# A change to a kernel

A Trainium2 kernel in raw Bass. Each change is traced through the code before it is run; then its result is given, and at the end why.

## The inputs

From the reference program:

~~~python
D_MODEL = 1024
BATCH = 1
SEQ = 256
DEPTH = 2
CTX_LEN = 256
GRID_W = 64
N_Q_HEADS = 8
N_KV_HEADS = 2
HEAD_DIM = 64
Q_PER_KV = N_Q_HEADS // N_KV_HEADS
ATTN_WIDTH = N_Q_HEADS * HEAD_DIM
KV_WIDTH = N_KV_HEADS * HEAD_DIM
WINDOW = 128
BLOCK = 128
ROPE_BASE = 10000.0
POOL_GROUPS = 4
POOL_GROUP_DIM = 64
POOL_WIDTH = POOL_GROUPS * POOL_GROUP_DIM
POOL_WINDOWS = (2, 4, 8, 16)
FOURIER_GROUPS = 4
FOURIER_GROUP_DIM = 64
FOURIER_WIDTH = FOURIER_GROUPS * FOURIER_GROUP_DIM
N_BRANCHES = 3
IN_SPLITS = (KV_WIDTH, 2 * KV_WIDTH, 2 * KV_WIDTH + ATTN_WIDTH,
             2 * KV_WIDTH + ATTN_WIDTH + POOL_WIDTH,
             2 * KV_WIDTH + ATTN_WIDTH + POOL_WIDTH + FOURIER_WIDTH)
IN_WIDTH = 2 * KV_WIDTH + ATTN_WIDTH + POOL_WIDTH + FOURIER_WIDTH + N_BRANCHES * D_MODEL
D_FF = 2816
CONV_WIDTH = 3
N_MOD = 6
EPS = 1e-6
NEG_INF = -1e30
HEAD_DIM_2 = D_MODEL // 16
SB_HEADS = 6
ML_HEADS = 6
SG_GROUPS = 4
SB_WIDTH = SB_HEADS * HEAD_DIM_2
Q_BLOCK = 128
def setup_inputs(seed=0):
    out = dict(first_inputs(seed))
    for name, value in second_inputs(seed + 1).items():
        if name != "x":
            out[name + "_2"] = value
    return out
def setup_inputs(seed=0):
    import zlib
    import numpy as np
    out = dict(_drawn_inputs(seed))
    spreads = {}
    factors = {'norm_mix': 6.584,
     'norm_ffn': 4.757,
     'attn_sink': 8.0,
     'pool_scale': 8.0,
     'sb_qn_g_2': 8.0,
     'sb_kn_g_2': 8.0,
     'ml_conv_b_2': 5.863,
     'ml_i_b_2': 64.0,
     'sg_vn_g_2': 8.0,
     'sg_b_2': 8.0,
     'out_g_2': 2.893,
     'norm2_g_2': 8.0}
    for name, (base, spread) in spreads.items():
        noise = np.random.default_rng([zlib.crc32(name.encode()), seed]).standard_normal(out[name].shape)
        drawn = base * np.exp(spread * noise) if base else spread * noise
        out[name] = __import__('jax').numpy.asarray(drawn.astype(out[name].dtype))
    for name, factor in factors.items():
        out[name] = (out[name] * factor).astype(out[name].dtype)
    return out
~~~

## The kernel

This version passes the check below. Parts that the changes do not touch are left out, as marked.

~~~python
from contextlib import ExitStack, contextmanager
import concourse.bass as bass
import numpy as np
from concourse import mybir
F32 = mybir.dt.float32
F32R = mybir.dt.float32r
U32 = mybir.dt.uint32
ALU = mybir.AluOpType
ACT = mybir.ActivationFunctionType
AX_X = mybir.AxisListType.X
P = 128
D = 1024
DC = D // P
DEPTH = 2
# ... lines 15 to 18 left out
MASKED = -1e30
# ... lines 20 to 27 left out
FC = FF // P
# ... lines 29 to 31 left out
QC = QW // P
# ... lines 33 to 43 left out
IN_TURN = (0, *range(1, 7), *range(11, 17), *range(21, 26))
PH, NK, TOPK = 8, 128, 16
HC = 2 * PH
# ... lines 47 to 50 left out
EARLY = 28
DENSE = 192
# ... lines 53 to 55 left out
RAW, SPLIT = 4, 2
# ... lines 57 to 87 left out
def stage(nc, *names, weights=None):
    sems, every = [], list(weights.loaded) if weights else []
    for name in names:
        sems.append(nc.alloc_semaphore(f"{name}_{nc.next_id()}"))
    with nc.Block(no_gpsimd_drain=True) as block:
        yield (block, *sems)
    for sem in SPENT:
        nc.release_semaphore(sem)
    SPENT[:] = every + sems
    for first, end in runs(sorted(sem.num for sem in SPENT)):
        nc.gpsimd.sem_clear(range(first, end))
# ... lines 99 to 110 left out
def tile(dram, n):
    return dram[bass.ds(n, 1)].rearrange("a p m -> p (a m)")
# ... lines 113 to 128 left out
def turns_ahead(eng, n, prepare, finish, first=False, unrolled=False, lead=None, given=False):
# ... lines 130 to 158 left out
    for _ in range(n):
        k.nc.tensor.matmul(k.ps[:, bank, 0:3 * P], k.const("ident"), k.const_sb[:, 0:3 * P], start=True, stop=True)
WEIGHT_SEMS = ("high_ready", "low_ready", "halves_used")
HALF = DC // 2
class Weights:
    def __init__(self, k, dram, base, n, width=D):
        self.nc, self.ring, self.split = k.nc, k.ring, k.split
        self.dram, self.base, self.n, self.width = dram, base, n, width
        self.loaded = [k.nc.alloc_semaphore(f"loaded_{k.nc.next_id()}") for _ in range(RAW)]
        self.begun, self.led, self.ahead, self.shift = 0, False, False, 0
        self.halves = [slice(0, width // 2), slice(width // 2, width)]
    def signals(self, high_ready, low_ready, halves_used):
        self.high_ready, self.low_ready, self.halves_used = high_ready, low_ready, halves_used
    def fetch(self, sp, i, s):
        sp.dma_start(self.ring[:, self.slot(s), 0:self.width], tile(self.dram, self.base + i * RAW + s)).then_inc(self.loaded[s], 16)
    def begin(self, sp, before=None, count=RAW):
        for s in range(self.begun, count):
            if before:
                sp.wait_ge(before.low_ready, (before.n - RAW + s + 1) * 2)
            self.fetch(sp, 0, s)
        self.begun = count
    def load(self, sp, ahead=None, rows=None, count=RAW):
# ... lines 181 to 197 left out
    def slot(self, s):
        return (s + self.shift) % RAW
    def half_slot(self, s):
        return (s + self.shift) % SPLIT
# ... lines 202 to 204 left out
        self.ahead, self.ahead_high, self.ahead_low = True, ahead_high, ahead_low
    def high_ahead(self, act, s, free=None):
        act.wait_ge(self.loaded[s], 16)
        for half, cols in enumerate(self.halves):
            if free:
                free(act, half)
            self.nc.scalar.activation(self.split[:, self.half_slot(s), 0, cols], self.ring[:, self.slot(s), cols], ACT.Copy).then_inc(self.ahead_high, 1)
    def low_ahead(self, eng, s, nth, ops=None):
        for half, cols in enumerate(self.halves):
# ... lines 214 to 225 left out
    def left(self, t):
        return lambda eng, half: eng.wait_ge(self.halves_used, (t + SPLIT) * 2 + half + 1)
    def high(self, act, i, s):
        if self.given(i, s):
            return
        act.wait_ge(self.loaded[s], i * 16 + 16)
        for half, cols in enumerate(self.halves):
            act.wait_ge(self.halves_used, (i * RAW + s) * 2 + half + 1)
            self.nc.scalar.activation(self.split[:, self.half_slot(s), 0, cols], self.ring[:, self.slot(s), cols],
                                      ACT.Copy).then_inc(self.high_ready, 1)
    def low(self, eng, i, s, ops=None):
        if self.given(i, s):
            return
        for half, cols in enumerate(self.halves):
            eng.wait_ge(self.high_ready, (i * RAW + s) * 2 + half + 1)
            (ops or self.nc.vector).tensor_tensor(
                self.split[:, self.half_slot(s), 1, cols], self.ring[:, self.slot(s), cols], self.split[:, self.half_slot(s), 0, cols].bitcast(F32),
                ALU.subtract).then_inc(self.low_ready, 1)
# ... lines 244 to 246 left out
        cols = self.halves[half]
# ... lines 248 to 254 left out
        cols = self.halves[half]
# ... lines 256 to 261 left out
    def used(self, i, s):
        return (i * RAW + s + 1 + SPLIT) * 2
# ... lines 264 to 268 left out
        for n, (first, end) in enumerate(sums):
# ... lines 270 to 276 left out
    def contract_native(self, pe, i, s, out, rhs):
        pe.wait_ge(self.loaded[s], i * 16 + 16)
        for c in range(DC):
            last = self.nc.tensor.matmul(out, self.ring[:, self.slot(s), c * P:(c + 1) * P], rhs(c), start=c == 0, stop=c == DC - 1)
        last.then_inc(self.halves_used, 2)
class ModRows:
    SEMS = ("row_loaded_0", "row_loaded_1", "row_loaded_2", "row_loaded_3", "row_added", "rows_summed", "rows_out", "row_columns",
            "rows_turned")
    def __init__(self, k, parts, places, sums, banks=(6, 7)):
# ... lines 286 to 294 left out
        self.loaded, self.added, self.summed = (loaded_0, loaded_1, loaded_2, loaded_3), added, summed
        self.rows_out, self.columns, self.turned = rows_out, columns, turned
    def load_tile(self, sp, t):
        l, part, _, c = self.tiles[t]
# ... lines 299 to 301 left out
    def begin(self, sp):
        for t in range(min(RAW, len(self.tiles))):
            self.load_tile(sp, t)
    def fetch(self, sp, place):
        for t in self.at.get(place, ()):
            if t >= RAW:
                self.load_tile(sp, t)
    def add(self, dve, place):
        for t in self.at.get(place, ()):
            l, part, buf, c = self.tiles[t]
            dve.wait_ge(self.loaded[t % RAW], 16 * (t // RAW) + 16)
            before = [p for p in self.parts[:t // DC] if p[2] == buf]
# ... lines 314 to 352 left out
        for n, (l, part, buf) in self.sums.get(place - 3, ()):
# ... lines 354 to 360 left out
class Norm:
# ... lines 362 to 367 left out
        first = behind.blocks if behind else 0
        self.total = k.ps[:, bank, first:first + self.blocks]
        self.root = k.rstd[:, 0:self.blocks]
        self.cols = [slice(s * SEQ, (s + 1) * SEQ) for s in range(self.streams)]
# ... lines 372 to 411 left out
    def slot(self, c):
        return self.work[:, c % self.work.shape[1], :]
# ... lines 414 to 419 left out
    def high(self, act, c):
        for s, t in enumerate(self.cols):
            h, high = self.slot(c)[:, t], self.k.hT[:, 0, c, t]
            act.wait_ge(self.scaled, c * self.streams + s + 1)
            if self.shift is None:
                self.nc.scalar.activation(high, h, ACT.Copy).then_inc(self.h_high, 1)
            else:
                self.nc.scalar.activation(high, h, ACT.Identity, bias=self.shift(c, s)).then_inc(self.h_high, 1)
    def low(self, dve, c):
        for s, t in enumerate(self.cols):
            h, high, low = self.slot(c)[:, t], self.k.hT[:, 0, c, t].bitcast(F32), self.k.hT[:, 1, c, t]
            dve.wait_ge(self.h_high, c * self.streams + s + 1)
            if self.shift is None:
                self.nc.vector.tensor_tensor(low, h, high, ALU.subtract).then_inc(self.h_low, 1)
            else:
                self.nc.vector.scalar_tensor_tensor(low, h, self.shift(c, s), high, ALU.add, ALU.subtract).then_inc(self.h_low, 1)
# ... lines 436 to 488 left out
def residual_stage(k, tokens, weights, chunks, src, gate, xT, ahead, norm, rows=None, also=None):
    nc, streams = k.nc, tokens // SEQ
    with stage(nc, *WEIGHT_SEMS, "chunk_high", "chunk_low", "summed", "added", *Norm.SUMS, "also_squared", "also_done", "ahead_high", "ahead_low",
# ... lines 492 to 507 left out
        def _(act):
            def split(i, s):
# ... lines 510 to 528 left out
        def _(dve):
            def split(i, s):
# ... lines 531 to 585 left out
    nc, parts, rows = k.nc, 2, 4
# ... lines 587 to 692 left out
        weights.led = True
# ... lines 694 to 762 left out
def natural_stage(k, weights, q_tokens, ahead, rows=None):
    nc, half = k.nc, NATURAL // 2
# ... lines 765 to 768 left out
    with stage(nc, *WEIGHT_SEMS, "summed", "copied", *(ModRows.SEMS if rows else ()), weights=weights) as (
# ... lines 770 to 802 left out
        def _(dve):
            def low(i, s):
                weights.low(dve, i, s)
                if rows:
                    rows.keep(dve, i * RAW + s)
# ... lines 808 to 813 left out
def attention_stage(k, q_tokens, reload=()):
# ... lines 815 to 819 left out
    with stage(nc, "scored", "masked", "max_ready", "exp_ready", "norm_step", "probs_ready", "turned",
# ... lines 821 to 833 left out
        def _(pe):
# ... lines 835 to 851 left out
            def weigh(u):
                b, _ = units[u]
                out, rows, _, _ = output(u)
                pe.wait_ge(probs_turned, u + 1)
                if u >= 4:
                    pe.wait_ge(kept, u - 3)
                first = first_key(b) // P
                for j in range(first, keys // P):
                    last = nc.tensor.matmul(out, k.natural[:, j, rows],
                                            k.probsT[:, u % 2, j * P:(j + 1) * P], start=j == first, stop=j == keys // P - 1)
                last.then_inc(weighed, 1)
# ... lines 863 to 958 left out
def pool_fourier_stage(k, q_tokens, ahead):
# ... lines 960 to 965 left out
    with stage(nc, "pooled", "pool_kept", "pool_mixed", "pool_high", "pool_scaled", "timed", "time_kept", "channeled",
# ... lines 967 to 1007 left out
        def _(dve):
# ... lines 1009 to 1013 left out
            for u in range(n):
                s, a = u // 2, u % 2
                dve.wait_ge(pool_mixed, u + 1)
                high, low = (k.branchT[:, p, QC + a, s * SEQ:(s + 1) * SEQ] for p in range(2))
# ... lines 1018 to 1022 left out
                high, low = (k.branchT[:, p, QC + 2 + a, s * SEQ:(s + 1) * SEQ] for p in range(2))
# ... lines 1024 to 1037 left out
def merge_stage(k, weights, tokens, ahead, rows=None):
    nc = k.nc
    gates, parts = 3, ((0, QC), (QC, QC + 2), (QC + 2, DC))
    t = slice(0, tokens)
    n_tiles = (gates + 1) * DC
    with stage(nc, *WEIGHT_SEMS, "gate_ready", "products", "merged", "ahead_high", "ahead_low", "chunk_high", "chunk_low", *(ModRows.SEMS if rows else ()), weights=weights) as (
# ... lines 1044 to 1053 left out
        def _(pe):
            def use(n, s):
                def branch(g):
                    pe.wait_ge(products, n * gates + g + 1)
                    return k.ps[:, gates + g, t]
                if s < gates:
                    pe.wait_ge(gate_ready, n * gates + s + 1)
                    weights.contract(pe, n, s, lambda n: k.ps[:, s, t], lambda c: lambda p: k.hT[:, p, c, t])
                else:
                    weights.contract(pe, n, s, branch, lambda c: lambda p: k.branchT[:, p, c, t], parts)
                if rows:
                    rows.sum_up(pe, n * RAW + s)
# ... lines 1066 to 1113 left out
def ffn_up_stage(k, weights, tokens, ahead, norm, rows=None):
    nc, streams = k.nc, tokens // SEQ
    t, n_tiles = slice(0, tokens), 2 * FC
# ... lines 1117 to 1119 left out
    with stage(nc, *WEIGHT_SEMS, "centred", "convolved", "activated", "finished", "ahead_high", "ahead_low", "chunk_high", "chunk_low", *Norm.SEMS, *(ModRows.SEMS if rows else ()),
# ... lines 1121 to 1124 left out
        weights.led = True
# ... lines 1126 to 1134 left out
        def _(pe):
            def use(i, s):
                pe.wait_ge(convolved, (i * RAW + s) * 2 + 2)
                weights.contract(pe, i, s, lambda n: k.ps[:, s, t], lambda c: lambda p: k.hT[:, p, c, t])
                if rows:
                    rows.sum_up(pe, i * RAW + s)
# ... lines 1141 to 1145 left out
        def _(act):
# ... lines 1147 to 1151 left out
            def activate(i, s):
                act.wait_ge(convolved, (i * RAW + s) * 2 + 10)
                nc.scalar.activation(k.conv[:, s, t], k.conv[:, s, t], ACT.Silu).then_inc(activated, 1)
# ... lines 1155 to 1214 left out
        first = l == 0
# ... lines 1216 to 1280 left out
def mixing_stage(k, weights, ahead, norm1, norm2, gains, loads):
    nc, ps, half = k.nc, k.ps, NATURAL2 // 2
    at = lambda p: (p // RAW, p % RAW)
    order = {p: t for t, p in enumerate(IN_TURN)}
# ... lines 1285 to 1315 left out
    with stage(nc, *WEIGHT_SEMS, "gains_in", "loads_in", "kept_0", "kept_1", "natural_kept", "gate_step", "log_step", "scan_step", "row_step",
# ... lines 1317 to 1333 left out
        weights.led = True
# ... lines 1335 to 1583 left out
        def _(act):
# ... lines 1585 to 1602 left out
            def keep_scores(heads):
                for h in heads:
                    act.wait_ge(scored, h + 1)
                    nc.scalar.activation(z[:, h, :], ps[:, 4 + h % 4, 0:width], ACT.Copy, scale=float(HD) ** -0.5).then_inc(score_kept, 1)
# ... lines 1607 to 1612 left out
            def split_chunk(n):
# ... lines 1614 to 1616 left out
                nc.scalar.activation(k.chunk[:, n % SPLIT, 0, :], k.y2T[:, MIX_ORDER[n], :], ACT.Copy).then_inc(chunk_high, 1)
            for p in range(MIX_TILES):
# ... lines 1619 to 1648 left out
                elif p == 12:
                    act.wait_ge(natural_kept, 2)
                    nc.scalar.activation(sg_v, sg_v, ACT.Gelu_apprx_tanh).then_inc(v_ready, 1)
# ... lines 1652 to 1680 left out
                elif p in (21, 22):
                    copy_out(p, u_of[:, p - 21, :], ACT.Gelu_apprx_tanh)
                    if p == 22:
                        act.wait_ge(state_summed, 1)
                        nc.scalar.activation(k.state, ps[:, 6, 0:pairs * P], ACT.Copy).then_inc(state_kept, 1)
                elif p in (23, 24, 25):
# ... lines 1687 to 1697 left out
                    else:
                        act.wait_ge(kept_0, kept_after(24))
                        act.wait_ge(kept_1, kept_after(25))
# ... lines 1701 to 1715 left out
            for c in range(DC):
                act.wait_ge(added, c // 2 + 1)
                norm2.square(act, c)
            ahead.high_ahead(act, 1, lambda eng, half: eng.wait_ge(summed, (half + 1) * HALF // 2))
        @block.vector
        def _(dve):
# ... lines 1722 to 1742 left out
            def keep_logs(part):
# ... lines 1744 to 1747 left out
                nc.vector.tensor_tensor(diagonal(keep, part), diagonal(keep, part), diagonal_mask("before"), ALU.mult).then_inc(keep_step, 1)
            def exponents(heads):
                for h in heads:
                    dve.wait_ge(suffixed, h + 1)
                    nc.vector.tensor_tensor(z[:, h, :], z[:, h, :], ps[:, 4 + h % 2, 0:width], ALU.subtract).then_inc(exponent, 1)
# ... lines 1753 to 1785 left out
            def chunk_lower(n):
                dve.wait_ge(chunk_high, n + 1)
                nc.vector.tensor_tensor(k.chunk[:, n % SPLIT, 1, :], k.y2T[:, MIX_ORDER[n], :], k.chunk[:, n % SPLIT, 0, :].bitcast(F32),
                                        ALU.subtract).then_inc(chunk_low, 1)
# ... lines 1790 to 1796 left out
            nc.vector.tensor_copy(f_row, ps[GATE_ROWS:GATE_ROWS + MLH, 0, 0:SEQ]).then_inc(kept_0, 1)
            dve.wait_ge(kept_0, 1)
# ... lines 1799 to 1893 left out
            nc.vector.tensor_tensor(k.y2T[:, YML:YML + pairs, :], k.y2T[:, YML:YML + pairs, :], o_of, ALU.mult).then_inc(gated, 1)
# ... lines 1895 to 1897 left out
            dve.wait_ge(gated, 1)
# ... lines 1899 to 1902 left out
            for m in range(DC // 2):
                dve.wait_ge(summed, m + 1)
                x = k.x2T[:, 2 * m:2 * m + 2, :]
                nc.vector.tensor_tensor(x, x, ps[:, m, :].rearrange("p (n t) -> p n t", n=2), ALU.add).then_inc(added, 1)
            dve.wait_ge(ahead_low, 2)
            ahead.low_ahead(dve, 1, 1)
def choose_stage(k, l, weights, norm, ahead):
    nc, pairs = k.nc, TB * PH
    n_tiles, low = HC + EARLY, -3.0e38
    last_turn = n_tiles // RAW - 1
    best = lambda half: slice(8 * half, 8 * half + 8)
    with stage(nc, *WEIGHT_SEMS, "keys_in", "kept", "scored", "scores_used", "row_step", "step", "gate_step", "turned",
               "slots_ready", "rows_spread", "rows_kept", "ahead_high", "ahead_low", *Norm.SEMS, weights=weights) as (
            block, high_ready, low_ready, halves_used, keys_in, kept, scored, scores_used, row_step,
            step, gate_step, turned, slots_ready, rows_spread, rows_kept, ahead_high, ahead_low, *norm_sems):
        weights.signals(high_ready, low_ready, halves_used)
        norm.signals(*norm_sems)
        weights.led = True
# ... lines 1921 to 1923 left out
        def _(sp):
            sp.dma_start(k.keysT, tile(k.peer_keys, l)).then_inc(keys_in, 16)
            def slot_free(before):
                if before < HC:
                    sp.wait_ge(low_ready, (before + 1) * 2 + int(before == 0))
                else:
                    sp.wait_ge(halves_used, weights.used(before // RAW, before % RAW))
# ... lines 1931 to 1939 left out
        def _(pool):
# ... lines 1941 to 1943 left out
            pool.wait_ge(ahead_low, 2 * SPLIT)
        @block.tensor
        def _(pe):
            def use(i, s):
                pe.wait_ge(kept, i * RAW + s + 1)
                weights.contract(pe, i, s, lambda n: k.ps[:, s, 0:SEQ], lambda c: lambda p: k.hT[:, p, c, :])
# ... lines 1950 to 1992 left out
            last.then_inc(turned, 1)
            use_early(last_turn, RAW - 1)
        @block.scalar
        def _(act):
            def high(i, s):
                weights.high(act, i + (s + SPLIT) // RAW, (s + SPLIT) % RAW)
            def keep_query(i, s):
                act.wait_ge(halves_used, weights.used(i, s))
                act.wait_ge(scored, i * RAW + s + 1)
                nc.scalar.activation(k.queryT[:, s, :], k.ps[:, s, 0:SEQ], ACT.Copy).then_inc(kept, 1)
            def keep_early(i, s):
                act.wait_ge(halves_used, weights.used(i, s))
                nc.scalar.activation(one(k.early, i * RAW + s - HC), k.ps[:, s, 0:DENSE], ACT.Gelu_apprx_tanh).then_inc(kept, 1)
# ... lines 2006 to 2019 left out
            for s in range(RAW):
                keep_early(last_turn, s)
                if s < 2:
                    act.wait_ge(rows_spread, s + 1)
                    nc.scalar.activation(k.x_rows[:, s * 512:(s + 1) * 512], k.ps[:, 2 * RAW - 1, :], ACT.Copy).then_inc(rows_kept, 1)
                if s >= RAW - SPLIT:
                    ahead.high_ahead(act, s % SPLIT, weights.left(HC - RAW + s))
                if s == 0:
                    act.wait_ge(gate_step, 1)
                    nc.scalar.activation(k.gates[:, :], k.gates[:, :], ACT.Exp).then_inc(gate_step, 1)
        @block.vector
        def _(dve):
# ... lines 2032 to 2088 left out
            late, few, place = k.late_at, k.place_few, k.place
# ... lines 2090 to 2110 left out
            gates = k.gates[:, :].rearrange("p (n k) -> p n k", k=TOPK)
            nc.vector.tensor_tensor(gates, k.pair_val[:, :, :], k.pair_val[:, :, 0:1].broadcast_to([P, pairs, TOPK]),
                                    ALU.subtract).then_inc(gate_step, 1)
            dve.wait_ge(gate_step, 2)
            nc.vector.reduce_sum(k.gate_sum[:, :], gates, AX_X).then_inc(gate_step, 1)
# ... lines 2116 to 2121 left out
            nc.vector.tensor_copy(k.ps[:, 2 * RAW - 1, 0:NK], k.const("iota")).then_inc(gate_step, 1)
# ... lines 2123 to 2125 left out
            for half in range(2):
# ... lines 2127 to 2129 left out
                nc.vector.tensor_copy(k.row_gate[to, :], k.gates[rows, SLOTS + half * ROWS_OF:SLOTS + (half + 1) * ROWS_OF]).then_inc(step, 1)
            dve.wait_ge(turned, 1)
            for n, x in enumerate((k.slot_i, k.slot_j, k.slot_gate)):
                nc.vector.tensor_copy(x[:, :], k.ps[:, RAW + n, 0:SEQ]).then_inc(slots_ready, 1)
def scatter_stage(k):
    nc, lot, lots, late = k.nc, 4, 4, NK - EARLY
# ... lines 2136 to 2151 left out
    with stage(nc, "one_hot", "gated", "spread", "copied", "weighted", "distance", "act_hot") as (
            block, one_hot, gated, spread, copied, weighted, distance, act_hot):
        @block.vector
        def _(dve):
# ... lines 2156 to 2162 left out
            def weigh_early(i, n):
                early = k.early[:, :, bass.ds(token(i, n), lot)]
                dve.wait_ge(copied, i * lots + n + 1)
                nc.vector.tensor_tensor(early, early, k.ps[:, n, :].rearrange("p (t j) -> p j t", t=lot)[:, 0:EARLY, :],
                                        ALU.mult).then_inc(weighted, 1)
            dve.sem_inc(weighted, lots)
            lagged(dve, one_hots, weigh_early, 3)
        @block.gpsimd
        def _(pool):
            with pool.Fori(0, turns_all) as i:
                for n in range(lots):
                    pool.wait_ge(one_hot, (i * lots + n) * 2 + 1)
                    hot = k.hot_i[:, n * lot:(n + 1) * lot, :]
                    gates = k.slot_gate[:, bass.ds(token(i, n), lot)].unsqueeze(2).broadcast_to([P, lot, NK])
                    nc.gpsimd.tensor_tensor(hot, hot, gates, ALU.mult).then_inc(gated, 1)
        @block.tensor
        def _(pe):
            pe.sem_inc(spread, lots)
            with pe.Fori(0, turns_all) as i:
                for n in range(lots):
                    pe.wait_ge(weighted, i * lots + n + 1)
                    pe.wait_ge(one_hot, (i * lots + n) * 2 + 2)
                    pe.wait_ge(act_hot, i * lots + n + 1)
                    pe.wait_ge(gated, i * lots + n + 1)
                    for u in range(lot):
                        last = nc.tensor.matmul(k.ps[:, n, u * NK:(u + 1) * NK], k.hot_i[:, n * lot + u, :],
# ... lines 2189 to 2192 left out
        def _(act):
# ... lines 2194 to 2200 left out
            def keep(i, n):
                act.wait_ge(spread, i * lots + n + 1 + lots)
                nc.scalar.activation(
                    k.dense[:, bass.ds(token(i, n) * late, lot * late)].rearrange("p (t j) -> p t j", t=lot),
# ... lines 2205 to 2258 stand in the diff
                    sp.dma_start(out_dram[:, 2 * m:2 * m + 2, :], k.x2T[:, 2 * m:2 * m + 2, :]).then_inc(stored, 16)
                sp.wait_ge(stored, 16 * pairs)
        @block.gpsimd
        def _(pool):
            for n in range(2 * sums):
                if n >= ROW_SLOTS:
                    pool.wait_ge(row_step, n - ROW_SLOTS + 1)
                at = k.row_at[:, n // sums, n % sums:n % sums + 1]
                nc.gpsimd.indirect_dma_start(row_slot(n), None, k.peer_rows, bass.IndirectOffsetOnAxis(ap=at, axis=0)).then_inc(
# ... lines 2268 to 2277 stand in the diff
                    v = weights.part(buf, half * 512, 512)
                    product(nc, outs[half], lambda p: k.weight[:, buf, 2 * p * P:(2 * p + 1) * P], v, first, last)
# ... lines 2280 to 2302 stand in the diff
                pe.wait_ge(kept_1, m // 2 + 1)
                for c in (2 * m, 2 * m + 1):
                    out, cols = k.ps[:, turned_in[m], c % 2 * SEQ:(c % 2 + 1) * SEQ], slice(c * P, (c + 1) * P)
                    nc.tensor.transpose(out[:, tokens], k.y_natural[:, 0, cols], k.const("ident"))
                    nc.tensor.matmul(out[:, both], k.y_natural[:, 1, cols], k.pair[:, :], start=True, stop=True)
                    ins = nc.tensor.matmul(out[:, DENSE:SEQ], k.y_rows[:, cols], k.pair[:, :], start=True, stop=True)
                ins.then_inc(turned, 1)
            if norm:
# ... lines 2311 to 2342 stand in the diff
                norm.warm(act)
            for m in range(pairs if norm else 0):
# ... lines 2345 to 2351 stand in the diff
                for cols, to in ((both, slice(DENSE, 2 * P)), (tokens, slice(2 * P, 3 * P))):
                    ins = nc.vector.tensor_tensor(k.weight[:, buf, to], w[:, cols], k.weight[:, buf, cols].bitcast(F32), ALU.subtract)
                ins.then_inc(weighted, 1)
            def split_early(j):
                w, high = one(k.early, j), k.weight[:, j % 2, 0:DENSE]
                dve.wait_ge(halves_used, (j + SPLIT) * 2 - 2)
# ... lines 2358 to 2381 stand in the diff
                nc.vector.tensor_tensor_reduce(row_slot(n), row_slot(n), k.x_rows, 1.0, 0.0, ALU.mult, ALU.add,
                                               k.row_act[:, n:n + 1]).then_inc(row_step, 1)
            def add_row(n):
                w = k.row_weight[:, n - sums:n - sums + 1]
# ... lines 2386 to 2390 left out
                    dve.wait_ge(row_step, n)
                    nc.vector.scalar_tensor_tensor(k.y_rows, row_slot(n), w, k.y_rows, ALU.mult, ALU.add).then_inc(row_step, 1)
            dve.sem_inc(weighted, 2)
# ... lines 2394 to 2408 stand in the diff
                    dve.wait_ge(row_gelu, 1)
                    nc.vector.tensor_tensor(k.row_weight[:, :], k.row_act[:, :], k.row_gate[:, :], ALU.mult).then_inc(row_weighed, 1)
                for n in [n for n, at in enumerate(adds_at) if at == t]:
# ... lines 2412 to 2418 stand in the diff
                dve.wait_ge(turned, m + 1)
                x = k.x2T[:, 2 * m:2 * m + 2, :]
                nc.vector.tensor_tensor(x, x, k.ps[:, turned_in[m], :].rearrange("p (n t) -> p n t", n=2), ALU.add).then_inc(added, 1)
            if norm:
                ahead.low_ahead(dve, 1, 1)
def second_block(k, scope, sb, out):
# ... lines 2425 to 2431 left out
    k.gelu, k.gated = sb(scope, "gelu", 2, SEQ), sb(scope, "gated", SEQ)
    hot = Carver(k.ring.rearrange("p s m -> p (s m)"))
    k.hot_i, k.hot_j = hot(16, NK), hot(16, NK)
    gates = sb(scope, "gates", SEQ * NK)
    k.pair, k.h2F = sb(scope, "pair", ROWS_OF), sb(scope, "h2F", DC, SEQ)
    k.row_at = sb(scope, "row_at", 2, ROWS_OF, dtype=U32)
    k.row_gate, k.row_act, k.row_weight = (sb(scope, f"row_{n}", ROWS_OF) for n in ("gate", "act", "weight"))
# ... lines 2439 to 2444 stand in the diff
    k.zT, k.natural2 = mix(ZC, SEQ), mix(TB, NATURAL2)
    k.y2T, k.squares = mix(DC, SEQ), mix(DC, SEQ)
    k.z, k.z_abs, k.keep = (mix(SBH, 3 * P) for _ in range(3))
    k.gate_rows, k.blank = mix(2, SEQ), mix(9 * SEQ)
    blank = Carver(k.blank)
    k.rows, k.soft, k.root = blank(6, SEQ), blank(SEQ), blank(2, SEQ)
# ... lines 2451 to 2454 left out
    choose = Carver(k.dense)
    k.queryT, k.keysT = choose(RAW, SEQ), choose(HC * NK)
    k.key_spare = choose(2, TB * NK)
# ... lines 2458 to 2463 left out
    k.key_i, k.key_j, k.gates, k.gate_sum = choose(TB * SLOTS), choose(TB * SLOTS), choose(TB * SLOTS), choose(pairs)
    k.cand, k.cand_spare = choose(pairs * TOPK * TOPK), choose(pairs * TOPK * TOPK)
    k.y_natural = Carver(k.dense)(TB, D)
    k.rows_in = [nc.alloc_semaphore(f"rows_in_{n}") for n in range(ROW_SLOTS)]
# ... lines 2468 to 2475 stand in the diff
        mixing_stage(k, k.mixing, w_choose, norm1, norm2, (k.small2("norm1"), small2[:, 0:gains]),
                     [(k.small2_sb[:, gains:], small2[:, gains:]), (k.const2_sb, k.const2_dram), (k.pair[:, :], k.pair_dram)])
        choose_stage(k, l, w_choose, norm2, w_experts)
        scatter_stage(k)
        k.mixing = None if last else Weights(k, k.w_mixing, (l + 1) * MIX_TILES, MIX_TILES)
        experts_stage(k, l, w_experts, None if last else norm1, k.mixing, out)
def layout2(x):
    x = {name[:-2]: a for name, a in x.items() if name.endswith("_2")}
    L = DEPTH
    cuts = np.cumsum([SBW, SBW, SBW, 2 * MLW, MLW, MLW, MLH, MLH, SGW])
    q, kk, v, mqk, mv, mo, mi, mf, su, sv = np.split(x["w_in"], cuts, axis=-1)
    w_if = np.zeros((L, D, P), np.float32)
    w_if[..., 0:MLH], w_if[..., GATE_ROWS:GATE_ROWS + MLH] = mi, mf
    pair = lambda g: np.tile(g, 2)[:, None]
    small2 = np.stack([packed(SMALL2, SMALL2_W, {
# ... lines 2491 to 2493 left out
        "out_g": chunked(x["out_g"][l]), "if_b": np.stack([x["ml_i_b"][l], x["ml_f_b"][l]], -1),
        "vn_g": np.broadcast_to(x["sg_vn_g"][l], (P, SGW)), "sg_b": x["sg_b"][l].reshape(1, -1),
        "sg_w": x["sg_w"][l].transpose(2, 0, 1)}) for l in range(L)])
# ... lines 2497 to 2505 stand in the diff
                             one_by_one(su), one_by_one(mo), x["w_out"].reshape(L, DC, P, D)[:, list(MIX_ORDER)]], axis=1)
# ... lines 2507 to 2513 stand in the diff
        self.nc = nc
    def const(self, name):
# ... lines 2516 to 2542 left out
def program(nc, dram, out):
# ... lines 2544 to 2546 left out
    k.x_in, k.cond_in, k.norm_final_in = dram["x_in"], dram["cond_in"], dram["norm_final_in"]
    k.const_dram, k.const1_dram, k.const2_dram = dram["const_dram"], dram["const1_dram"], dram["const2_dram"]
    k.pair_dram = dram["pair_dram"]
    k.small1_dram, k.small2_dram = dram["small1_dram"], dram["small2_dram"]
# ... lines 2551 to 2557 stand in the diff
        k.ps = ctx.enter_context(nc.psum_tensor("ps", [P, 8, 512], F32))
        k.const_sb = sb(ctx, "const_sb", CONST_W)
        k.rstd = sb(ctx, "rstd", tokens)
        k.x2T = sb(ctx, "x2T", DC, SEQ)
        k.ring = sb(ctx, "ring", RAW, D)
        k.split = sb(ctx, "split", SPLIT, 2, D, dtype=F32R)
        k.mixing = Weights(k, k.w_mixing, 0, MIX_TILES)
# ... lines 2565 to 2581 left out
def packed(table, width, parts):
    out = np.zeros((P, width), np.float32)
# ... lines 2584 to 2589 left out
def constants():
    i = np.arange(P)
    q, key = np.arange(SEQ)[None, :], np.arange(P)[:, None]
    before = np.concatenate([key < q, (key < np.arange(P)[None, :])], axis=1).astype(np.float32)
# ... lines 2594 to 2601 left out
    return packed(CONST, CONST_W, {
# ... lines 2603 to 2605 left out
        "before": before, "not_before": (1 - before) * MASKED, "ahead": np.tile((1 - causal) * -MASKED, (1, 2)),
# ... lines 2607 to 2645 left out
    l, rows, cols = w.shape
    a = w.reshape(l, rows // P, P, cols // P, P).transpose(0, 3, 2, 1, 4)
    return np.ascontiguousarray(a).reshape(l * cols // P, P, rows)
def layout(x):
    x = {name: np.asarray(a) for name, a in x.items()}
    L = DEPTH
# ... lines 2652 to 2683 left out
def kernel(**inputs):
# ... lines 2685 to 2688 left out
    dram = {name: nc.dram_tensor(name, a.shape, F32, kind="ExternalInput").ap() for name, a in feed.items()}
# ... lines 2690 to 2693 left out
~~~

## The check

Each version is built for the chip and then run in the instruction-level simulator with its race detector on. The run must end, and the outputs must be finite and agree with the reference within bounds. A version can fail by a data race, a semaphore race, a deadlock, NaN or inf, wrong values, a read of memory that it has not written, or a refusal by the build. The simulator fills memory that was never written with NaN and refuses most reads of bytes that still belong to an earlier tile.

## Change 1, to the kernel above

~~~diff
--- before.py
+++ after.py
@@ -2205,54 +2205,54 @@
                     k.ps[:, n, :].rearrange("p (t j) -> p t j", t=lot)[:, :, EARLY:NK], ACT.Copy).then_inc(copied, 1)
             lagged(act, one_hots, keep, 1)
 def experts_stage(k, l, weights, norm, ahead, out_dram):
-    nc, n_tiles = k.nc, EARLY + 2 * (NK - EARLY)
-    first_turn, last_turn = EARLY // RAW, n_tiles // RAW - 1
-    dense = k.dense[:, :].rearrange("p (t j) -> p t j", j=NK - EARLY)
+    nc, rows = k.nc, NK - EARLY
+    dense = k.dense[:, :].rearrange("p (t j) -> p t j", j=rows)
     outs = [k.ps[:, 2 + n, :] for n in range(4)]
     pairs, turned_in = DC // 2, (0, 1, 7, 2)
     tokens, both = slice(0, P), slice(P, DENSE)
-    def turn_tiles(i, first=False, last=False):
-        j = 2 * (i - first_turn) + EARLY
-        return [(True, j, 0) if first else (False, j - 1, 1), (True, j + 1, 1), (False, j, 0),
-                (False, j + 1, 1) if last else (True, j + 2, 0)]
-    def late_tile(t):
-        i, s = t // RAW, t % RAW
-        return turn_tiles(i, i == first_turn, i == last_turn)[s]
-    is_v = lambda t: t < EARLY or not late_tile(t)[0]
-    v_of = lambda t: t if t < EARLY else late_tile(t)[1]
-    v_tile = {v_of(t): t for t in range(n_tiles) if is_v(t)}
+    order = [*((True, j) for j in range(EARLY)), (False, 0), (False, 1),
+             *(x for r in range(rows - 2) for x in ((True, EARLY + r), (False, r + 2))), (True, NK - 2), (True, NK - 1)]
+    is_v = [v for v, _ in order]
+    v_used = lambda j: (j + 1 + SPLIT) * 2
     sums = ROWS_OF
-    places = sorted([*range(3, EARLY, 4), *(t for t in range(EARLY, n_tiles) if is_v(t)), *range(EARLY + 1, n_tiles - 8, 9)])
+    places = sorted([*range(3, EARLY, 4), *(t for t in range(EARLY, len(order)) if is_v[t]), *range(EARLY + 1, len(order) - 8, 9)])
     dots_at, adds_at = places[:sums], places[-sums:]
     gelu_at, weigh_at = dots_at[-1] + 1, dots_at[-1] + 2
     assert weigh_at < adds_at[0], (weigh_at, adds_at[0])
     row_slot = lambda n: k.row_ring[:, n % ROW_SLOTS, :]
     rows_there = lambda n: 16 * (l * len(range(n % ROW_SLOTS, 2 * sums, ROW_SLOTS)) + n // ROW_SLOTS + 1)
-    with stage(nc, *WEIGHT_SEMS, "gelu_done", "weight_step", "weighted", "kept_0", "kept_1", "turned", "added", "stored", "ahead_high", "ahead_low",
+    with stage(nc, *WEIGHT_SEMS, "u_in_0", "u_in_1", "u_in_2", "u_in_3", "u_done", "gelu_done", "weight_step", "weighted", "kept_0", "kept_1", "turned", "added", "stored", "ahead_high", "ahead_low",
                "row_step", "row_gelu", "row_weighed", *Norm.SUMS, weights=weights) as (
-            block, high_ready, low_ready, halves_used, gelu_done, weight_step, weighted, kept_0, kept_1, turned, added, stored, ahead_high, ahead_low,
+            block, high_ready, low_ready, halves_used, u_in_0, u_in_1, u_in_2, u_in_3, u_done, gelu_done, weight_step, weighted, kept_0, kept_1, turned, added, stored, ahead_high, ahead_low,
             row_step, row_gelu, row_weighed, squared, sums_done):
         weights.signals(high_ready, low_ready, halves_used)
+        u_in = (u_in_0, u_in_1, u_in_2, u_in_3)
         if norm:
             norm.sum_signals(squared, sums_done)
             ahead.follow(weights)
             ahead.split_ahead(ahead_high, ahead_low)
         @block.sync
         def _(sp):
-            def slot_free(before):
-                if is_v(before):
-                    sp.wait_ge(low_ready, (v_of(before) + 1) * 2)
+            early_there = lambda q: ((q + 1) * D - 1) // DENSE
+            def fetch_u(q):
+                if q >= RAW:
+                    sp.wait_ge(u_done, q - RAW + 1)
                 else:
-                    sp.wait_ge(halves_used, weights.used(before // RAW, before % RAW))
+                    sp.wait_ge(weighted, early_there(q) + 3)
+                sp.dma_start(k.u_ring[:, q % RAW, :], tile(k.peer_u, l * rows + q)).then_inc(u_in[q % RAW], 16)
             weights.begin(sp)
-            for t in range(RAW, n_tiles):
-                slot_free(t - RAW)
-                weights.fetch(sp, t // RAW, t % RAW)
+            first_u = {early_there(q) + RAW: q for q in range(RAW)}
+            for j in range(RAW, NK):
+                sp.wait_ge(low_ready, (j - RAW + 1) * 2)
+                weights.fetch(sp, j // RAW, j % RAW)
+                if j in first_u:
+                    fetch_u(first_u[j])
+                if j - EARLY - 2 >= RAW:
+                    fetch_u(j - EARLY - 2)
+            for q in range(rows - 2, rows):
+                fetch_u(q)
             if ahead:
-                for s in range(RAW):
-                    slot_free(n_tiles - RAW + s)
-                    ahead.fetch(sp, 0, s)
-                ahead.begun = RAW
+                ahead.begin(sp, weights)
             if not norm:
                 for m in range(pairs):
                     sp.wait_ge(added, m + 1)
@@ -2268,10 +2268,14 @@
                     k.rows_in[n % ROW_SLOTS], 16)
         @block.tensor
         def _(pe):
-            def activate(i, s, j, buf):
-                pe.wait_ge(gelu_done, j - EARLY + 1)
-                weights.contract_native(pe, i, s, k.ps[:, buf, 0:DENSE], lambda c: k.h2F[:, c, 0:DENSE])
-            def combine(i, s, j, buf, first, last):
+            def activate(q, i, m):
+                pe.wait_ge(gelu_done, q + 1)
+                pe.wait_ge(u_in[m % RAW], i * 16 + m // RAW * 16 + 16)
+                for c in range(DC):
+                    last = nc.tensor.matmul(k.ps[:, m % 2, 0:DENSE], k.u_ring[:, m % RAW, c * P:(c + 1) * P], k.h2F[:, c, 0:DENSE],
+                                            start=c == 0, stop=c == DC - 1)
+                last.then_inc(u_done, 1)
+            def combine(j, buf, first, last):
                 pe.wait_ge(weighted, j + 3)
                 for half in range(2):
                     pe.wait_ge(low_ready, j * 2 + half + 1)
@@ -2280,23 +2284,25 @@
                     for p in range(2):
                         ins = nc.tensor.matmul(outs[2 + half], k.weight[:, buf, P:2 * P], v(p), start=first and p == 0, stop=last and p == 1)
                     ins.then_inc(halves_used, 1)
-            def use(i, first=False, last=False):
-                for s, (is_u, j, buf) in enumerate(turn_tiles(i, first, last)):
-                    if is_u:
-                        activate(i, s, j, buf)
-                    else:
-                        combine(i, s, j, buf, False, last and s == RAW - 1)
+            def late_row(i, m):
+                combine(i * RAW + m + EARLY, m % 2, False, False)
+                activate(i * RAW + m + 2, i, m + 2)
             weights.slots_free(pe)
             hold_clock(k, 7, 1)
-            for s in range(RAW):
-                combine(0, s, s, s % 2, s == 0, False)
-            with pe.Fori(1, first_turn) as i:
+            for j in range(RAW):
+                combine(j, j % 2, j == 0, False)
+            with pe.Fori(1, EARLY // RAW) as i:
                 for s in range(RAW):
-                    combine(i, s, i * RAW + s, s % 2, False, False)
-            use(first_turn, first=True)
-            with pe.Fori(first_turn + 1, last_turn) as i:
-                use(i)
-            use(last_turn, last=True)
+                    combine(i * RAW + s, s % 2, False, False)
+            for q in range(2):
+                activate(q, 0, q)
+            with pe.Fori(0, (rows - 2) // RAW) as i:
+                for m in range(RAW):
+                    late_row(i, m)
+            for m in range((rows - 2) % RAW):
+                late_row((rows - 2) // RAW, m)
+            for j in range(NK - 2, NK):
+                combine(j, j % 2, False, j == NK - 1)
             pe.wait_ge(row_step, 2 * sums)
             for m in range(pairs):
                 pe.wait_ge(kept_0, m // 2 + 1)
@@ -2311,32 +2317,28 @@
                 norm.add_up(pe)
         @block.scalar
         def _(act):
-            def activate(i, s, j, buf):
-                act.wait_ge(halves_used, weights.used(i, s))
-                act.wait_ge(weighted, j + 1)
-                nc.scalar.activation(k.gelu[:, buf, 0:DENSE], k.ps[:, buf, 0:DENSE], ACT.Gelu_apprx_tanh).then_inc(gelu_done, 1)
+            def activate(q):
+                act.wait_ge(u_done, q + 1)
+                act.wait_ge(weighted, q + EARLY + 1)
+                nc.scalar.activation(k.gelu[:, q % 2, 0:DENSE], k.ps[:, q % 2, 0:DENSE], ACT.Gelu_apprx_tanh).then_inc(gelu_done, 1)
             def high(j):
-                t = v_tile[j]
-                act.wait_ge(weights.loaded[t % RAW], 16 * (t // RAW + 1))
+                act.wait_ge(weights.loaded[j % RAW], 16 * (j // RAW + 1))
                 for half, cols in enumerate(weights.halves):
-                    act.wait_ge(halves_used, (v_tile[j - SPLIT] + SPLIT) * 2 + half + 1)
-                    nc.scalar.activation(weights.split[:, weights.half_slot(j), 0, cols], weights.ring[:, weights.slot(t), cols],
-                                         ACT.Copy).then_inc(high_ready, 1)
+                    act.wait_ge(halves_used, v_used(j - SPLIT) + half - 1)
+                    nc.scalar.activation(weights.split[:, weights.half_slot(j), 0, cols], weights.ring[:, weights.slot(j), cols], ACT.Copy).then_inc(high_ready, 1)
             act.sem_inc(gelu_done, 2)
             weights.high_given(act)
-            for t in range(n_tiles):
-                if is_v(t) and v_of(t) + SPLIT < NK:
-                    high(v_of(t) + SPLIT)
-                if t >= EARLY:
-                    is_u, j, buf = late_tile(t)
-                    if is_u:
-                        activate(t // RAW, t % RAW, j, buf)
+            for t, (v, n) in enumerate(order):
+                if v and n + SPLIT < NK:
+                    high(n + SPLIT)
+                if not v:
+                    activate(n)
                 if t == gelu_at:
                     act.wait_ge(row_step, sums)
                     nc.scalar.activation(k.row_act[:, :], k.row_act[:, :], ACT.Gelu_apprx_tanh).then_inc(row_gelu, 1)
             if norm:
-                ahead.high_ahead(act, 0, weights.left(n_tiles - 2))
-            act.wait_ge(halves_used, weights.used(last_turn, RAW - 1))
+                ahead.high_ahead(act, 0, weights.left(NK - 2))
+            act.wait_ge(halves_used, v_used(NK - 1))
             for half in range(2):
                 nc.scalar.activation(k.y_natural[:, 0, half * 512:(half + 1) * 512], outs[half], ACT.Copy).then_inc(kept_0, 1)
             if norm:
@@ -2345,7 +2347,7 @@
                 act.wait_ge(added, m + 1)
                 nc.scalar.activation(norm.squares[:, 2 * m:2 * m + 2, :], k.x2T[:, 2 * m:2 * m + 2, :], ACT.Square).then_inc(squared, 2)
             if norm:
-                ahead.high_ahead(act, 1, weights.left(n_tiles - 1))
+                ahead.high_ahead(act, 1, weights.left(NK - 1))
         @block.vector
         def _(dve):
             def lows(w, buf):
@@ -2358,24 +2360,21 @@
                 nc.vector.tensor_copy(high, w).then_inc(weight_step, 1)
                 dve.wait_ge(weight_step, j + 1)
                 lows(w, j % 2)
-            def weigh(t, j, buf):
+            def weigh(q):
+                j, buf = q + EARLY, q % 2
                 high = k.weight[:, buf, 0:DENSE]
-                dve.wait_ge(gelu_done, j - EARLY + 3)
+                dve.wait_ge(gelu_done, q + 3)
                 dve.wait_ge(weighted, j + 2)
-                if t < EARLY + 2:
-                    dve.wait_ge(halves_used, weights.used(first_turn - 1, RAW - 2 + t - EARLY))
-                else:
-                    dve.wait_ge(halves_used, weights.used(first_turn, 2) + (j - EARLY - 2) * 4)
-                nc.vector.tensor_tensor(k.gated[:, 0:DENSE], k.gelu[:, buf, 0:DENSE], dense[:, :, j - EARLY], ALU.mult).then_inc(weight_step, 1)
+                dve.wait_ge(halves_used, v_used(j - 2))
+                nc.vector.tensor_tensor(k.gated[:, 0:DENSE], k.gelu[:, buf, 0:DENSE], dense[:, :, q], ALU.mult).then_inc(weight_step, 1)
                 dve.wait_ge(weight_step, j * 2 - EARLY + 1)
                 nc.vector.tensor_copy(high, k.gated[:, 0:DENSE]).then_inc(weight_step, 1)
                 dve.wait_ge(weight_step, j * 2 - EARLY + 2)
                 lows(k.gated, buf)
             def low(j):
-                t = v_tile[j]
                 for half, cols in enumerate(weights.halves):
                     dve.wait_ge(high_ready, j * 2 + half + 1)
-                    nc.vector.tensor_tensor(weights.split[:, weights.half_slot(j), 1, cols], weights.ring[:, weights.slot(t), cols],
+                    nc.vector.tensor_tensor(weights.split[:, weights.half_slot(j), 1, cols], weights.ring[:, weights.slot(j), cols],
                                             weights.split[:, weights.half_slot(j), 0, cols].bitcast(F32), ALU.subtract).then_inc(low_ready, 1)
             def dot(n):
                 dve.wait_ge(k.rows_in[n % ROW_SLOTS], rows_there(n))
@@ -2394,15 +2393,13 @@
             weights.low_given(dve)
             for j in range(SPLIT):
                 split_early(j)
-            for t in range(n_tiles):
-                if is_v(t) and v_of(t) + SPLIT < NK:
-                    low(v_of(t) + SPLIT)
+            for t, (v, n) in enumerate(order):
+                if v and n + SPLIT < NK:
+                    low(n + SPLIT)
                 if t + SPLIT < EARLY:
                     split_early(t + SPLIT)
-                if t >= EARLY:
-                    is_u, j, buf = late_tile(t)
-                    if is_u:
-                        weigh(t, j, buf)
+                if not v:
+                    weigh(n)
                 for n in [n for n, at in enumerate(dots_at) if at == t]:
                     dot(n)
                 if t == weigh_at:
@@ -2412,7 +2409,7 @@
                     add_row(sums + n)
             if norm:
                 ahead.low_ahead(dve, 0, 0)
-            dve.wait_ge(halves_used, weights.used(last_turn, RAW - 1))
+            dve.wait_ge(halves_used, v_used(NK - 1))
             for half in range(2):
                 nc.vector.tensor_copy(k.y_natural[:, 1, half * 512:(half + 1) * 512], outs[2 + half]).then_inc(kept_1, 1)
             for m in range(pairs):
@@ -2439,6 +2436,7 @@
     tail = Carver(gates[:, DENSE * NK:])
     k.early = gates[:, 0:EARLY * DENSE].rearrange("p (j t) -> p j t", j=EARLY)
     k.dense = gates[:, EARLY * DENSE:DENSE * NK]
+    k.u_ring = gates[:, 0:RAW * D].rearrange("p (s m) -> p s m", s=RAW)
     k.x_rows, k.y_rows, k.row_ring = tail(D), tail(D), tail(ROW_SLOTS, D)
     mix = Carver(gates)
     k.const2_sb, k.small2_sb = mix(CONST2_W), mix(SMALL2_W)
@@ -2468,8 +2466,7 @@
     for l in range(DEPTH):
         last = l == DEPTH - 1
         w_choose = Weights(k, k.w_choose, l * (HC + EARLY), HC + EARLY)
-        expert_tiles = EARLY + 2 * (NK - EARLY)
-        w_experts = Weights(k, k.peer_uv, l * expert_tiles, expert_tiles)
+        w_experts = Weights(k, k.peer_v, l * NK, NK)
         norm1 = Norm(k, SEQ, lambda c, s: k.small2("norm1")[:, c:c + 1], None, k.x2T, 6, k.squares)
         norm2 = Norm(k, SEQ, lambda c, s: k.small2("norm2")[:, c:c + 1], None, k.x2T, 6, k.h2F)
         small2, gains = tile(k.small2_dram, l), SMALL2["norm1"][1]
@@ -2497,9 +2494,6 @@
     pu = x["peer_u"].reshape(L, NK, NK, DC, P).transpose(0, 2, 4, 3, 1).reshape(L, NK, P, D)
     pv = x["peer_v"].reshape(L, NK, NK, D).transpose(0, 2, 1, 3)
     query = tiled(x["peer_wq"]).reshape(L, HC, P, D)
-    uv = np.empty((L, EARLY + 2 * (NK - EARLY), P, D), np.float32)
-    uv[:, :EARLY], late = pv[:, :EARLY], uv[:, EARLY:]
-    late[:, 0], late[:, 1:-1:2], late[:, 2:-1:2], late[:, -1] = pu[:, EARLY], pu[:, EARLY + 1:], pv[:, EARLY:-1], pv[:, -1]
     one_by_one = lambda w: tiled(w).reshape(L, -1, P, D)
     natural = np.concatenate([v, mv, sv], -1).reshape(L, DC // 2, 2, P, 2, NATURAL2 // 2).transpose(4, 0, 1, 3, 2, 5).reshape(2, L, DC // 2, P, D)
     mixing = np.concatenate([one_by_one(w_if), one_by_one(q), one_by_one(kk), natural[1], one_by_one(mqk), natural[0],
@@ -2507,7 +2501,7 @@
     return {
         "small2_dram": small2, "w_mixing": mixing.reshape(L * MIX_TILES, P, D), "w_choose": np.concatenate([query, pu[:, :EARLY]], axis=1).reshape(-1, P, D),
         "peer_keys": x["peer_keys"].transpose(0, 4, 1, 2, 3).reshape(L, P, HC * NK),
-        "peer_uv": uv.reshape(-1, P, D), "peer_rows": np.stack([x["peer_u"], x["peer_v"]], axis=1).reshape(-1, D),
+        "peer_u": pu[:, EARLY:].reshape(-1, P, D), "peer_v": pv.reshape(-1, P, D), "peer_rows": np.stack([x["peer_u"], x["peer_v"]], axis=1).reshape(-1, D),
     }
 class Kit:
     def __init__(self, nc):
@@ -2551,7 +2545,7 @@
     k.w_mod, k.w_qk, k.w_natural = dram["w_mod"], dram["w_qk"], dram["w_natural"]
     k.w_merge, k.w_out, k.w_up, k.w_down = dram["w_merge"], dram["w_out"], dram["w_up"], dram["w_down"]
     k.w_mixing, k.w_choose = dram["w_mixing"], dram["w_choose"]
-    k.peer_keys, k.peer_uv, k.peer_rows = dram["peer_keys"], dram["peer_uv"], dram["peer_rows"]
+    k.peer_keys, k.peer_u, k.peer_v, k.peer_rows = dram["peer_keys"], dram["peer_u"], dram["peer_v"], dram["peer_rows"]
     with ExitStack() as ctx:
         def sb(scope, name, *shape, dtype=F32):
             return scope.enter_context(nc.sbuf_tensor(name, [P, *shape], dtype))
~~~

### Trace

1. Hunks in order.
- `experts_stage` head: the merged tile numbering gives way to `order`, `is_v`, `v_used`; new semaphores `u_in_0..3` and `u_done`.
- sync: V tiles stay in `k.ring`; U tiles go to `k.u_ring`; the next weights are fetched through `ahead.begin(sp, weights)`.
- tensor: `activate` reads `k.u_ring` into banks 0 and 1 and increments `u_done`, no longer `halves_used`; the loops become `late_row`.
- scalar and vector: waits recomputed through `v_used`, ring slots indexed by V number.
- `second_block`: `k.u_ring = gates[:, 0:RAW * D]`; weights now use `peer_v`, base `l * NK`, n = 128.
- `layout2` and `program`: `peer_uv` split into `peer_u` and `peer_v`.

2. Is the order of work preserved? `rows` = 100. `order` is 28 V, U0, U1, then for r = 0..97 the pair V(28+r), U(r+2), then V126, V127: 28+2+196+2 = 228 entries. The removed `turn_tiles` gave u28,u29,v28,u30 and then v29,u31,v30,u32: the same sequence, with U counted from 28. So `places`, `dots_at`, `gelu_at` and `weigh_at` keep their values, and the assert holds as before.

3. `halves_used`. The removed native contraction added 2 per U tile; now only `combine` adds 2 (one per half). Since `used` is `(i * RAW + s + 1 + SPLIT) * 2`, the start value is 4. After combine j the value is 4+2(j+1) = `v_used(j)`.
- Scalar `high(j)` waits `v_used(j-2)+half-1`: for j=30, 61 and 62, the two halves of combine 28. Correct.
- `split_early(j)` waits `(j + SPLIT) * 2 - 2` = 2j+2 = `v_used(j-2)`: the weight buffer is free.
- `weigh(q)` waits `v_used(j-2)`: for q=0, 58, combine 26, same buffer. Correct.
- `left(NK - 2)` waits 257 and 258, combine 126; `left(NK - 1)` waits 259 and 260, combine 127. The total is 260, so no wait exceeds it.

4. Tensor loop indices. `Fori(0, 24)`, m = 0..3: combine(4i+m+28, buf m%2), activate(4i+m+2, i, m+2). First trip: combine 28, U2, combine 29, U3, combine 30, U4, combine 31, U5. For U4, m argument 4: slot 0, wait i*16+16+16 = 32, the second load of slot 0. At i=10, argument 5: U45, slot 1, wait 160+32 = 192 = 16*(45//4+1). Tail: `late_row(24, 0)` and `(24, 1)`: combines 124, 125 and U98, U99 with waits 400 on slots 2 and 3, each loaded 25 times. Then combines 126 and 127 with j%2. Every index appears once, and buffer parity equals q%2 and j%2 because 28 and 4 are even.

5. Banks 0 and 1, and `k.gelu`. `activate(q)` on the tensor engine waits `gelu_done` q+1; with the initial 2, that is gelu q-2 finished reading the bank. Scalar waits `u_done` q+1, then `weighted` q+29 = 2+28+(q-1): `weigh(q-2)` has read that gelu buffer. `weigh(q)` waits `gelu_done` q+3, its own gelu. Each bank alternates between writer and reader, in order.

6. Who owns the bytes of `k.u_ring`? Columns 0..4095 of `gates`; `k.early` is 0..5375 and `k.dense` starts at 5376. So dense, and `y_natural` inside it, are clear; the tail starts at 24576. Slot 0 (0..1023) overlaps early 0..5, slot 1 early 5..10, slot 2 early 10..15 (15 ends at 3071), slot 3 early 16..21. `early_there` gives 1023//192=5, 2047//192=10, 15 and 4095//192=21. The wait is `weighted` >= 8, 13, 18, 24; after the split of early j `weighted` is j+3. Both `lows` instructions read `w`, but only the second increments. Could the first still be reading? The Trainium skill's PSUM page calls VectorE's queue strict FIFO; its warning about DVE, on the VectorE page, concerns a later DVE op that reads too soon, not an earlier read outliving a later op's finish. That closes it: when the second finishes, the copy and first subtract have done their reads.

7. Reuse: `fetch_u(q)` for q >= 4 waits `u_done` q-3, the last matmul of U(q-4) in that slot; the PSUM page states matmuls start and complete in program order. `u_in[q%4]` never has two loads in flight, since `u_done` for q-4 follows the tensor engine's wait on that load. So a full multiple of 16 always belongs to one known load.

8. Can sync's order lock? `first_u` = {9:0, 14:1, 19:2, 25:3}. At j=9, weighted 8 means early 5, split at t=3 after low(5); tile 5 is loaded and combine 3 (12) needs only tiles up to 3. At j=25, weighted 24 is early 21, at t=19, with low(21). Nothing later is needed. From j=34, `fetch_u(j-30)` runs to 97 at j=127, then 98 and 99.

9. Middle trip of the same question: U(r+2) is needed in late_row r, fetched at j=r+32, behind low_ready of tile r+28. low(r+28) sits at entry V(r+26), after weigh(r-1), which needs gelu(r-1), hence U(r-1) from late_row r-3, and combine r+25, also late_row r-3. high(r+28) needs combine r+26, late_row r-2. `fetch_u` itself needs U(r-2). All precede late_row r on the tensor queue, so no cycle. For r=97: U99 waits `u_done` 96, U95, long past.

10. First U entries: scalar activate(0) follows high(29); the tensor engine reaches U0 after combine 27, needing low 27. U0 and U1 are then computed, weigh(0) gives weighted 31, combine 28 runs, and high(30) proceeds. It moves.

11. V ring: fetch j waits `low_ready` (j-3)*2, low of tile j-4, itself after its high. Scalar waits `loaded[j%4]` 16*(j//4+1); the last, tile 127, is 512. Tiles 0 and 1 are split beforehand through the given lines; those are left out, but the names and counts they use are unaltered.

12. `ahead.begin(sp, weights)`: waits `(128-4+s+1)*2` = 250..256, low of tiles 124..127, the occupants of slots 0..3 if the shift is 0. `follow` is left out; n goes from 228 to 128, both multiples of 4, so a shift taken from n is equal. 256 is reached by low(127).

13. Weight-step counts in `weigh`: j=28 waits 29 after 28 early increments plus one, then 30. j=127: 227 and 228. They match. Combine 127 waits weighted 130 = 2+28+100.

14. Data: `peer_u` tile `l*100+q` is `pu[l, 28+q]`; `peer_v` tile `l*128+j` is `pv[l, j]`. The shape [P, D] fits the slot of 1024 columns. Both are assigned in `program` before use. Matmul operands are F32 in SBUF, K=128, output 192 columns within one bank: legal. No SBUF is added.

15. A later user of `gates`: `norm.squares`, in its `mix` carve, is written after `added`, which follows `turned`, after every U matmul. The next mixing stage is behind the block end. All `u_in` increments are awaited before the stage's `sem_clear`. Closed.

16. Weighing: no fault was found. The riskiest access is the first U loads over `k.early`, closed by `sp.wait_ge(weighted, early_there(q) + 3)`; next is the sync queue order, shown free of a cycle. The forecast is a pass, with the left-out `follow` and given lines as the remaining doubt.

Verdict before the run: it passes the check (chance of passing: 88 in 100).

### Result

The version passed the check. It also gave the right result on a Trainium2 chip.

## Why change 1 passed

A near version failed with a data race:

~~~text
RaceCondition: Single-core race (core 0)
READ(ring) without proper synchronization with prior op WRITE(ring) that updates loaded_20556 to 32, but this READ only waited on loaded_20556 >= 16 since its last clear or decrement (128 increments before that are not counted). The prior op is SDMA packets on HWDGE queue of SP (qSPDynamicHW) engines 0,1,2,3,4,5,6,7,8,9,10,11,12,13,14,15 (#735 on engine 0).
[cut]
~~~

From that version to this one:

~~~diff
--- before.py
+++ after.py
@@ -2326,5 +2326,5 @@
                 for half, cols in enumerate(weights.halves):
                     act.wait_ge(halves_used, v_used(j - SPLIT) + half - 1)
-                    nc.scalar.activation(weights.split[:, j % SPLIT, 0, cols], weights.ring[:, j % RAW, cols], ACT.Copy).then_inc(high_ready, 1)
+                    nc.scalar.activation(weights.split[:, weights.half_slot(j), 0, cols], weights.ring[:, weights.slot(j), cols], ACT.Copy).then_inc(high_ready, 1)
             act.sem_inc(gelu_done, 2)
             weights.high_given(act)
@@ -2375,6 +2375,6 @@
                 for half, cols in enumerate(weights.halves):
                     dve.wait_ge(high_ready, j * 2 + half + 1)
-                    nc.vector.tensor_tensor(weights.split[:, j % SPLIT, 1, cols], weights.ring[:, j % RAW, cols],
-                                            weights.split[:, j % SPLIT, 0, cols].bitcast(F32), ALU.subtract).then_inc(low_ready, 1)
+                    nc.vector.tensor_tensor(weights.split[:, weights.half_slot(j), 1, cols], weights.ring[:, weights.slot(j), cols],
+                                            weights.split[:, weights.half_slot(j), 0, cols].bitcast(F32), ALU.subtract).then_inc(low_ready, 1)
             def dot(n):
                 dve.wait_ge(k.rows_in[n % ROW_SLOTS], rows_there(n))
~~~

The fragile place is which part of `k.ring` holds V tile j. `fetch` loads into `self.ring[:, self.slot(s), 0:self.width]`, and `slot` returns `(s + self.shift) % RAW`, while the counter stays `self.loaded[s]`. The rewritten `high` must therefore wait on `loaded[j % RAW]`, with `low` behind it through `high_ready`, but both must read `weights.ring[:, weights.slot(j), cols]`. They do, and `half_slot(j)` likewise follows the shift for the split halves.

The near version read `weights.ring[:, j % RAW, cols]` after the same wait. With a shift that is not a multiple of RAW, that place is filled under another tile's counter. The message fits: the write raised one `loaded` semaphore to 32, its second load, while the read had waited on it only to 16. The message names a READ of `ring`, not the instruction; the scalar copy in `high` is likely, since `low` comes after it. Only the two index expressions differ, so a nonzero shift here follows from the failure; the printed constructor sets it to 0, and the lines that change it are left out.

In the passing kernel before the change, `weights.slot(t)` and `weights.half_slot(j)` did this work. The deciding rule is in the code: the counter goes by tile number, the address by `slot`. The separate U ring has no shift, and its writer and reader both use the unshifted number modulo `RAW`.

The trace in hindsight. The forecast was right. Steps 3, 4, 7 and 9 carry it: `halves_used` ends at 260, U45 waits for 192, and each U load follows the U tile four before it. Step 11 closes the V ring on the `loaded` and `low_ready` counts without saying that reader and `fetch` both go through `slot`, the point the near version broke. Step 12 meets the shift only for `ahead.begin`, and rests on the left-out `follow`. The pass settles in the simulator that the queue order has no cycle, that the first U loads do not race with `k.early`, and that the `follow` and given lines fit; the chip run gave the right result.

To carry over. When a change rewrites ring readers by hand, compare the address expression as well as the wait with the loader's: here the counter goes by tile number and the place by `slot`, which adds `self.shift`.
